# A change to a kernel

A Trainium2 kernel in raw Bass. Each change is traced through the code before it is run; then its result is given, and at the end why.

## The inputs

From the reference program:

~~~python
D_MODEL = 1024
BATCH = 1
SEQ = 1024
DEPTH = 1
DEC_BATCH = 8
DEC_SEQ = 1
PAST_LEN = 8192
PAGE_SIZE = 128
E_CONV = D_MODEL
E_POOL = D_MODEL
CONV_WIDTH = 31
CONV_BUF = CONV_WIDTH - 1
POOL_WINDOWS = (2, 4, 8, 16)
N_POOL_GROUPS = len(POOL_WINDOWS)
POOL_GROUP = E_POOL // N_POOL_GROUPS
POOL_BUF = max(POOL_WINDOWS) - 1
N_BRANCH = 2
D_IN = 3 * E_CONV + 2 * E_POOL + N_BRANCH * D_MODEL
RMS_EPS = 1e-6
LN_EPS = 1e-5
kernel_name = "conv_pool_gated_hybrid_step"
_drawn_inputs = setup_inputs
def setup_inputs(seed: int = 0) -> dict:
    key = jax.random.key(seed)
    ks = jax.random.split(key, 24)
    f32 = jnp.float32
    nrm = lambda k, s, sc: jax.random.normal(k, s, f32) * sc
    return {
        "x_prompt": nrm(ks[0], (BATCH, SEQ, D_MODEL), 1.0),
        "x_sample": nrm(ks[1], (DEC_BATCH, DEC_SEQ, D_MODEL), 1.0),
        "state_conv": nrm(ks[2], (DEPTH, DEC_BATCH, CONV_BUF, E_CONV), 1.0),
        "state_pool": nrm(ks[3], (DEPTH, DEC_BATCH, POOL_BUF, E_POOL), 1.0),
        "c_prompt": nrm(ks[4], (BATCH, D_MODEL), 1.0),
        "c_sample": nrm(ks[5], (DEC_BATCH, D_MODEL), 1.0),
        "w_ada": nrm(ks[6], (DEPTH, D_MODEL, 3 * D_MODEL), 0.5 * D_MODEL ** -0.5),
        "b_ada": nrm(ks[7], (DEPTH, 3 * D_MODEL), 0.01),
        "g_norm": 1.0 + nrm(ks[8], (DEPTH, D_MODEL), 0.02),
        "w_in": nrm(ks[9], (DEPTH, D_MODEL, D_IN), D_MODEL ** -0.5),
        "w_dw": nrm(ks[10], (DEPTH, CONV_WIDTH, E_CONV), CONV_WIDTH ** -0.5),
        "b_dw": nrm(ks[11], (DEPTH, E_CONV), 0.01),
        "ln_g": 1.0 + nrm(ks[12], (DEPTH, E_CONV), 0.02),
        "ln_b": nrm(ks[13], (DEPTH, E_CONV), 0.01),
        "w_a_out": nrm(ks[14], (DEPTH, E_CONV, D_MODEL), E_CONV ** -0.5),
        "w_grp": nrm(ks[15], (DEPTH, N_POOL_GROUPS, POOL_GROUP, POOL_GROUP), POOL_GROUP ** -0.5),
        "pool_scale": 1.0 + nrm(ks[16], (DEPTH, E_POOL), 0.1),
        "w_b_out": nrm(ks[17], (DEPTH, E_POOL, D_MODEL), E_POOL ** -0.5),
        "w_out": nrm(ks[18], (DEPTH, D_MODEL, D_MODEL), D_MODEL ** -0.5),
        "g_final": 1.0 + nrm(ks[19], (D_MODEL,), 0.02),
    }
def setup_inputs(seed=0):
    import zlib
    import numpy as np
    out = dict(_drawn_inputs(seed))
    spreads = {}
    factors = {'b_ada': 4.135,
     'g_norm': 2.839,
     'b_dw': 8.0,
     'ln_g': 8.0,
     'ln_b': 8.0,
     'pool_scale': 5.896,
     'g_final': 2.836}
    for name, (base, spread) in spreads.items():
        noise = np.random.default_rng([zlib.crc32(name.encode()), seed]).standard_normal(out[name].shape)
        drawn = base * np.exp(spread * noise) if base else spread * noise
        out[name] = __import__('jax').numpy.asarray(drawn.astype(out[name].dtype))
    for name, factor in factors.items():
        out[name] = (out[name] * factor).astype(out[name].dtype)
    return out
~~~

## The kernel

This version passes the check below. Parts that the changes do not touch are left out, as marked.

~~~python
from contextlib import ExitStack
import concourse.bass as bass
from concourse import mybir
F32 = mybir.dt.float32
F32R = mybir.dt.float32r
ACT = mybir.ActivationFunctionType
ALU = mybir.AluOpType
AX_X = mybir.AxisListType.X
P = 128
D = 1024
SEQ = 1024
NSAMP = 8
TOK = SEQ + NSAMP
CHUNKS = 3
CW = TOK // CHUNKS
KT = D // P
# ... lines 17 to 19 left out
POOL_MAX = 16
POOL_BUF = POOL_MAX - 1
DOUBLINGS = 4
NMOD = 1 + NSAMP
ADA_CHUNK = 512
ADA_BLOCKS = ADA_CHUNK // P
QUAD = 32
QUADS = P // QUAD
QCOLS = TOK // QUADS
TOKBS = 4
TOKB = CW // TOKBS
RMS_EPS = 1e-6
LN_EPS = 1e-5
HALF = TOK // 2
HALVES = (slice(0, HALF), slice(HALF, TOK))
QW = HALF // 2
KH = KT // 2
FORM_COLS = KH * P
FIRST_JOBS = [("glu_gate", 0), ("glu_gate", 1), ("glu_value", 0), ("glu_value", 1)]
JOB_B = len(FIRST_JOBS)
JOB_A = JOB_B + KT
JOB_OUT = JOB_A + KT
JOBS = JOB_OUT + KT
PAIR_ORDER = [
# ... lines 44 to 50 left out
N = len(PAIR_ORDER)
PAIR_OF = {pair: n for n, pair in enumerate(PAIR_ORDER)}
MIX_IN = {3: (0, 0), 4: (0, 1), 9: (1, 0), 10: (1, 1), 16: (2, 0), 17: (2, 1), 23: (3, 0), 24: (3, 1)}
# ... lines 54 to 59 stand in the diff
def item_table():
    items = [(form, 0) for form in ("P1", "P5", "P6", "P2", "P7")]
    for n in range(1, N):
# ... lines 63 to 65 left out
        else:
            items += [("P5", n), ("P2", n)]
    return items + [("P4", N - 1), ("P3", N - 1)]
# ... lines 69 to 74 stand in the diff
def act_output_table():
    done = {}
    for q, (form, n) in enumerate(ITEMS):
# ... lines 78 to 91 left out
        slot = AT["P3", PAIR_OF["pool_in", g]] + 2
# ... lines 93 to 112 left out
    form, n = ITEMS[slot - 1] if slot else ("", 0)
# ... lines 114 to 116 left out
    if form in ("P5", "P3"):
# ... lines 118 to 121 left out
    if slot in POOL_STEPS:
# ... lines 123 to 126 left out
    for slot in reversed(range(LAST)):
        lag[slot] = min(LAG, lag[slot + 1] + SLOT_COST - slot_cost(slot + 1))
    return lag
def tap_table():
    taps = {slot: [] for slot in range(LAST + 1)}
    lag = lag_table()
    clock, late, left, g, last_x = 0, 0, {0: 0, 1: 0}, -1, 1
    for slot in range(LAST + 1):
        clock = max(clock, late + slot * SLOT_COST) + slot_cost(slot)
        if slot in TAPS_FROM["P3"]:
            g += 1
            left[0] = CONV_W - 1
        if slot in TAPS_FROM["P4"]:
            left[1] = CONV_W - 1
        due = g + 1 < PAIRS and slot == AT["P5", PAIR_OF["glu_value", g + 1]]
        while left[0] + left[1]:
# ... lines 143 to 149 left out
            last_x = x
# ... lines 151 to 153 left out
    while left[0] + left[1]:
# ... lines 155 to 157 left out
        last_x = x
    late_taps = taps[LAST - 1][1:] + taps[LAST]
    taps[LAST - 1], taps[LAST] = taps[LAST - 1][:1], []
    return taps, late_taps + rest
TAPS, REST_TAPS = tap_table()
# ... lines 163 to 169 stand in the diff
POOL_STORE_AT = later("P3", "pool_in", 10)
# ... lines 171 to 179 left out
SUMS_0_AT = 5
SUMS_1_AT = 6
SPREAD_AT = 3
OUT_PARTS = [(0, 0, 4), (0, 4, KT), (1, 0, 4), (1, 4, KT), (2, 0, 2), (2, 2, 4), (2, 4, 6), (2, 6, KT)]
B_HI = [0, 1, 2, 3, 8, 9, 10, 11]
B_LO = [4, 5, 6, 7, 12, 13, 14, 15]
N_PAR = CONV_W + 2
N_POOLC = DOUBLINGS + 1 + 2 * POOL_MAX
def lo_count(s):
    return 2 + s + 1 if s < JOB_B else s + 1
def raw_count(s):
    return 16 * (s // 2 + 1) if s < JOB_B else 16 * (s // 2)
def build(nc, t):
    with ExitStack() as ctx:
        base = (nc.sbuf_base + 31) // 32 * 32
        def at(name, shape, dt, offset):
            return nc.alloc_sbuf_tensor_at(name, [P] + shape, dt, offset=offset)
        ROW = TOK * 4
        zone_h = base
        zone_g = zone_h + 2 * KT * ROW
        zone_b = zone_g + 2 * KT * ROW
        zone_rest = zone_b + KT * ROW + 448
        hr = at("hr", [2 * KT, TOK], F32R, zone_h)
        hf = at("hf", [2 * KT, TOK], F32, zone_h)
        gr = at("gr", [2 * KT, TOK], F32R, zone_g)
        gf = at("gf", [2 * KT, TOK], F32, zone_g)
        bf = at("bf", [KT, TOK], F32, zone_b)
# ... lines 207 to 211 left out
        def place(name, shape, dt):
            size = 4
            for n in shape:
                size *= n
            o = cursor[0]
            cursor[0] += (size + 31) // 32 * 32
            return at(name, shape, dt, o)
# ... lines 219 to 226 left out
        w_raw = place("w_raw", [2, KT * P], F32)
        raw_at = zone_rest
        raw4 = at("raw4", [4, FORM_COLS], F32, raw_at)
# ... lines 230 to 232 left out
        w_hi = at("w_hi", [2, KT * P], F32R, pool_at)
        w_lo = at("w_lo", [2, KT * P], F32R, pool_at + 2 * KT * P * 4)
        row_mean = place("row_mean", [TOK], F32)
        stage_lo = place("stage_lo", [2, TOK], F32)
        stage_hi = place("stage_hi", [2, TOK], F32)
        pool_s1 = place("pool_s1", [POOL_MAX + SEQ], F32)
# ... lines 239 to 249 left out
        eye = place("eye", [P], F32)
        tok_rstd = place("tok_rstd", [CHUNKS * TOKBS], F32)
# ... lines 252 to 261 stand in the diff
        row_rstd = stage_hi[:, 1, :]
        full_a = stage_hi[:, 1, :]
        G_NORM, LN_G, LN_B, G_FINAL = range(4)
        ps8 = ctx.enter_context(nc.psum_tensor("ps8", [P, 8, 512], F32))
# ... lines 266 to 269 left out
        def bank_a(n):
            return ps8[:, n % 2 * 2:n % 2 * 2 + 2, 0:QW]
        bank_b = ps8[:, 4:6, 0:QW]
        bank_c = ps8[:, 6:8, 0:QW]
        def halves(ap):
            return ap.rearrange("p (c t) -> p c t", c=2)
        def row_of(n, x):
# ... lines 277 to 279 left out
            if kind == "glu_value":
                return conv_u[:, x, CONV_BUF:CONV_BUF + TOK]
# ... lines 282 to 288 stand in the diff
                return w_hi[:, s, cols_], w_lo[:, s, cols_]
            if q < 2:
                cols_ = slice(q * FORM_COLS, (q + 1) * FORM_COLS)
                return w_hi[:, 0, cols_], w_lo[:, 0, cols_]
            return hr[:, q % 4, HALF:HALF + FORM_COLS], hr[:, KT + q % 4, HALF:HALF + FORM_COLS]
# ... lines 294 to 300 left out
        def cols(c):
            return slice(c * CW, (c + 1) * CW)
        def sem(name):
            return ctx.enter_context(nc.semaphore(name))
# ... lines 305 to 310 left out
        raw_full = [sem("raw_full0"), sem("raw_full1")]
        first_half_loaded = [sem("first_half_loaded0"), sem("first_half_loaded1")]
        raw_loaded = [sem(f"raw_loaded{i}") for i in range(4)]
# ... lines 314 to 317 left out
        y_loaded = [sem(f"y_loaded{i}") for i in range(4)]
        siluz_loaded = sem("siluz_loaded")
        siga_loaded = [sem("siga_loaded0"), sem("siga_loaded1")]
        xres_loaded = [sem("xres_loaded0"), sem("xres_loaded1")]
        stage_free = [sem(f"stage_free{i}") for i in range(4)]
        y_free = sem("y_free")
        conv_state_stored = sem("conv_state_stored")
        pool_state_stored = sem("pool_state_stored")
# ... lines 326 to 345 left out
        t_summed = sem("t_summed")
        t_hi_done = sem("t_hi_done")
        t_lo_done = sem("t_lo_done")
# ... lines 349 to 351 left out
        gate_ready = sem("gate_ready")
        w_hi_done = sem("w_hi_done")
        w_lo_done = sem("w_lo_done")
        pe_done = sem("pe_done")
# ... lines 356 to 358 left out
        sum_added = [sem("sum_added0"), sem("sum_added1")]
        item_hi = sem("item_hi")
        item_lo = sem("item_lo")
        item_done = sem("item_done")
        seeded = sem("seeded")
        u2_ready = sem("u2_ready")
        u3_ready = sem("u3_ready")
        c11_out = sem("c11_out")
        c12_out = sem("c12_out")
        c21_out = sem("c21_out")
        c22_out = sem("c22_out")
# ... lines 370 to 375 left out
        dve_evac = sem("dve_evac")
# ... lines 377 to 398 left out
        m_lo_done = sem("m_lo_done")
# ... lines 400 to 405 stand in the diff
        f_spread = sem("f_spread")
# ... lines 407 to 411 left out
        def _(sp):
# ... lines 413 to 506 left out
            def load_main(s):
                if s < JOB_B + 4:
                    sp.wait_ge(item_lo, LAST + 4)
                else:
                    sp.wait_ge(w_lo_done, lo_count(s - 2))
                sp.dma_start(w_raw[:, s % 2, :], t["w_main"][MAIN_B + s - JOB_B]).then_inc(raw_full[s % 2], 16)
# ... lines 513 to 537 left out
            sp.wait_ge(pe_done, JOB_A)
# ... lines 539 to 541 left out
            sp.dma_start(gf[:, KT + 2:2 * KT, :], t["sig_a"][:, 2:KT]).then_inc(siga_loaded[1], 16)
            load_main(JOB_A + 3)
# ... lines 544 to 557 stand in the diff
            sp.wait_ge(out_stored, 16 * len(OUT_PARTS))
# ... lines 559 to 565 stand in the diff
            return t["w_sums"][2 * c:2 * c + 2, n].rearrange("a p c -> p a c")
        @block.gpsimd
        def _(pool):
# ... lines 569 to 573 left out
            def add_row(r):
                pool.wait_ge(y_free, 16 * (r // 2 + 1))
                if r:
                    pool.wait_ge(mean_added, 16 * r)
                pool.dma_start(row_mean[:], t["y_conv"][:, r, :], accum_op=ALU.add).then_inc(mean_added, 16)
            def sum_phase(c, k):
# ... lines 580 to 598 left out
                if k == 3:
                    pool.wait_ge(copied, copies + 16)
                    pool.dma_start(s2, a11, accum_op=ALU.add).then_inc(added, 16)
# ... lines 602 to 604 left out
                if k == 5:
# ... lines 606 to 621 stand in the diff
                quad = slice(k % QUADS * QUAD, (k % QUADS + 1) * QUAD)
                return nc.tensor.matmul(bank[quad, :], c_act[:, k, :], w[:, k, :], start=(k < QUADS), stop=(k >= KT - QUADS),
                                        tile_position=(0, k % QUADS * QUAD))
            def modulation_turn(bank, rows):
                for j in range(ADA_BLOCKS):
                    last = nc.tensor.matmul(bank[:, j * NMOD:(j + 1) * NMOD], rows[:, j * P:(j + 1) * P], pick[:], start=True, stop=True)
# ... lines 628 to 726 left out
            def block_product(q, bank, x_hi, x_lo, n_k=KH, start=False):
                wh, wl = ring(q)
                for k in range(n_k):
                    w_cols = slice(k * P, (k + 1) * P)
                    for c in range(2):
                        t_cols = slice(c * QW, (c + 1) * QW)
                        nc.tensor.matmul(bank[:, c, :], wh[:, w_cols], x_hi[:, k, t_cols], start=start and k == 0, stop=False,
                                         skip_group_check=True)
                        nc.tensor.matmul(bank[:, c, :], wh[:, w_cols], x_lo[:, k, t_cols], start=False, stop=False,
                                         skip_group_check=True)
                    for c in range(2):
                        t_cols = slice(c * QW, (c + 1) * QW)
                        last = nc.tensor.matmul(bank[:, c, :], wl[:, w_cols], x_hi[:, k, t_cols], start=False, stop=(k == n_k - 1),
                                                skip_group_check=True)
                return last
# ... lines 742 to 813 left out
            def job_pairs(first, count, hi, lo):
                for s in range(first, first + count):
                    pe.wait_ge(w_lo_done, lo_count(s))
                    pe.wait_ge(dve_evac, s - 1 - JOB_B)
                    job(s % 2, hi, lo)
# ... lines 819 to 845 left out
            def single(s, hi, lo, before_k=None):
                pe.wait_ge(w_lo_done, lo_count(s))
                pe.wait_ge(dve_evac, s - 1 - JOB_B)
                job(s % 2, hi, lo, before_k=before_k)
            def gate_chunk(n):
                pe.wait_ge(gate_loaded, 16 * (n + 1))
                for k in range(KT):
                    last = modulation_product(aux[:, n, :], k, gate_raw)
# ... lines 854 to 865 left out
            single(JOB_A + 5, a_hi, a_lo)
# ... lines 867 to 874 stand in the diff
                        t0 = c * CW + b * TOKB
                        last = nc.tensor.matmul(aux[0:TOKB, c % 2, b:b + 1], row[:, t0:t0 + TOKB], ones[:, 0:1],
                                                start=(n == 0), stop=(n == len(rows) - 1))
                last.then_inc(f_var_done, 1)
            def spread(c):
                pe.wait_ge(f_inverse_ready, c)
                for b in range(TOKBS):
                    column = tok_rstd[0:TOKB, c * TOKBS + b:c * TOKBS + b + 1]
                    last = nc.tensor.matmul(aux[:, c % 2, b * TOKB:(b + 1) * TOKB], column.broadcast_to([TOKB, P]),
# ... lines 884 to 915 stand in the diff
            def split_hi(slot, n, loaded):
                act.wait_ge(raw_full[slot], loaded)
                nc.scalar.activation(w_hi[:, slot, 0:n], w_raw[:, slot, 0:n], ACT.Copy).then_inc(w_hi_done, 1)
# ... lines 919 to 983 left out
            def item_split(q):
                n = item_columns(q)
                if q < 2:
                    act.wait_ge(pe_done, 3)
                elif q < 6:
# ... lines 989 to 998 stand in the diff
                evac_first(s)
            for form in ("P6", "P7", "P5", "P4"):
                act.wait_ge(t_summed, 3 if form == "P6" else 4)
                nc.scalar.activation(tr[:, T_OF[form], 0], tf[:, T_OF[form], 1], ACT.Copy).then_inc(t_hi_done, 1)
# ... lines 1003 to 1037 left out
            for slot in range(1, LAST + 1):
# ... lines 1039 to 1077 left out
                if slot in POOL_HI_AT:
                    g, x = POOL_HI_AT[slot]
                    act.wait_ge(p_ready, 2 * g + x + 1)
# ... lines 1081 to 1087 stand in the diff
                    act.dma_start(sum_output(c, 2), a21).then_inc(sum_first[(c - 2) % 6], 16)
                if slot == LAST - 2:
# ... lines 1090 to 1094 left out
            c12_function(N - 1)
            store_tile(N - 1, 0)
# ... lines 1097 to 1103 stand in the diff
            for c in range(CHUNKS):
                act.wait_ge(mean_done, c + 1)
                nc.scalar.activation(row_mean[:, cols(c)], aux[:, c % 2, 0:CW], ACT.Copy).then_inc(mean_ready, 1)
            for e in range(KT):
# ... lines 1108 to 1110 left out
                nc.scalar.activation(hf[:, e, :], bf[:, e, :], ACT.Square).then_inc(y_squared, 1)
# ... lines 1112 to 1130 left out
            for m in range(KT):
                if m in (3, 4):
                    n = m - 3
                    act.wait_ge(gate_done, n + 1)
                    nc.scalar.activation(gate_rows[:], aux[:, n, :], ACT.Copy).then_inc(gate_rows_ready, 1)
# ... lines 1136 to 1153 stand in the diff
                else:
# ... lines 1155 to 1157 left out
        def _(dve):
            v = nc.vector
            links = [0]
            def link(ins):
                links[0] += 1
                ins.then_inc(dve_chain, 1)
                dve.wait_ge(dve_chain, links[0])
# ... lines 1165 to 1245 left out
            def first_value(x):
                s = 2 + x
                dve.wait_ge(pe_done, s + 1)
                dve.wait_ge(act_evac, x + 1)
                v.tensor_tensor(by_chunk(conv_u[:, x, CONV_BUF:CONV_BUF + TOK]), ps_job(s), by_chunk(stage_hi[:, x, :]), ALU.mult).then_inc(glu_evac, 1)
                dve.wait_ge(glu_evac, x + 1)
                state_column("glu_value", 0, x)
            def item_lo_part(q):
# ... lines 1254 to 1260 stand in the diff
                    dve.wait_ge(conv_state_stored, 32 * g)
# ... lines 1262 to 1266 left out
                if kind in STORED and n != STORES[0]:
                    dve.wait_ge(stage_free[2 + x], 16 * STORES.index(n))
            def results(slot):
                form, n = ITEMS[slot - 1]
                kind, g = PAIR_ORDER[n]
                first, second = HALVES
# ... lines 1273 to 1413 left out
                b_split_lo(e)
# ... lines 1415 to 1421 stand in the diff
                dve.wait_ge(pe_done, s + 1)
                dve.wait_ge(sigb_loaded[m // 2], 16)
                row = hf[:, KT + m, :]
                v.tensor_tensor(by_chunk(row), ps_job(s), by_chunk(row), ALU.mult).then_inc(dve_evac, 1)
# ... lines 1426 to 1462 left out
            for m in range(KT):
# ... lines 1464 to 1472 left out
                v.tensor_tensor(gr[:, KT + m, :], m_row, gr[:, m, :].bitcast(F32), ALU.subtract).then_inc(m_lo_done, 1)
                if m in (4, 5):
                    n = m - 4
                    dve.wait_ge(gate_turned, n + 1)
                    v.tensor_tensor(mod[:, 4 + n, :, :], aux[:, n, 0:ADA_BLOCKS * NMOD].rearrange("p (j n) -> p j n", j=ADA_BLOCKS),
                                    wide(ada_b[:, 4 + n, :], NMOD), ALU.add).then_inc(gate_ready, 1)
            def new_x(m, c0, c1):
                gate = mod[:, 4 + m // 4, m % 4, :]
# ... lines 1481 to 1512 stand in the diff
                dve.wait_ge(f_std_ready, c + 1)
# ... lines 1514 to 1516 left out
            def norm(rstd):
                c, m0, m1 = next(parts)
# ... lines 1519 to 1541 stand in the diff
            for _ in range(4):
                norm(aux[:, 0, 0:CW])
def kernel(**inputs):
# ... lines 1545 to 1595 left out
    for k, shape in outs.items():
# ... lines 1597 to 1603 stand in the diff
        return x.transpose(2, 1, 0).reshape(x.shape[2], D)
# ... lines 1605 to 1610 left out
~~~

## The check

Each version is built for the chip and then run in the instruction-level simulator with its race detector on. The run must end, and the outputs must be finite and agree with the reference within bounds. A version can fail by a data race, a semaphore race, a deadlock, NaN or inf, wrong values, a read of memory that it has not written, or a refusal by the build. The simulator fills memory that was never written with NaN and refuses most reads of bytes that still belong to an earlier tile.

## Change 1, to the kernel above

~~~diff
--- before.py
+++ after.py
@@ -54,6 +54,13 @@
 FIRST_PAIR_BLOCK = len(FIRST_JOBS)
 MAIN_B = FIRST_PAIR_BLOCK + 2 * N
 MIX_WIDTH = 2 * P
+SUM_CHUNKS = N // 2 + 1
+OUT_A, OUT_B = N, N + 1
+OUT_TILE = {OUT_A: 2, OUT_B: 4}
+OUT_ITEMS = [("P1", OUT_A), ("P1", OUT_B), ("P6", OUT_A), ("P2", OUT_A), ("P7", OUT_A), ("P5", OUT_A), ("P4", OUT_A), ("P3", OUT_A),
+             ("P6", OUT_B), ("P2", OUT_B), ("P7", OUT_B), ("P5", OUT_B), ("P4", OUT_B), ("P3", OUT_B)]
+OUT_AT = {item: i for i, item in enumerate(OUT_ITEMS)}
+FIRST_STRASSEN = JOB_OUT + 2
 STORED = {"conv_z": "silu_z", "merge_a": "sig_a", "merge_b": "sig_b"}
 STORES = [n for n, (kind, _) in enumerate(PAIR_ORDER) if kind in STORED]
 W_IN_PART = {"glu_value": 0, "glu_gate": 1, "conv_z": 2, "pool_in": 3, "pool_z": 4, "merge_a": 5, "merge_b": 6}
@@ -69,6 +76,9 @@
 ITEMS = item_table()
 LAST = len(ITEMS)
 AT = {item: q for q, item in enumerate(ITEMS)}
+OUT_LAST = LAST + len(OUT_ITEMS)
+OUT_SPLIT = LAST + 4
+OUT_T_LO = ["P6", "P7", "P5", "P4"]
 SUM_OF = {"P5": 0, "P6": 1, "P7": 2, "P3": 3}
 SUMS_ADDED = {"P5": 32, "P7": 32, "P6": 48, "P3": 64}
 T_OF = {"P6": 0, "P7": 1, "P5": 2, "P4": 3}
@@ -163,7 +173,7 @@
 Y_STORE_AT = {max(slot for slot in TAPS if (g, 0) in TAPS[slot] or (g, 1) in TAPS[slot]) + 7: g for g in range(PAIRS - 1)}
 def later(form, kind, slots):
     return {(AT[form, PAIR_OF[kind, g]] if (kind, g) in PAIR_OF else 0) + slots: g for g in range(PAIRS)}
-MEAN_AT = {3 * 9 + 1: 0, 3 * 9 + 2: 1, 3 * 12 + 1: 2, 3 * 12 + 2: 3}
+MEAN_AT = {3 * 9 + 1: 0, 3 * 9 + 2: 1, 3 * 12 + 1: 2, 3 * 12 + 2: 3, 3 * 13 + 1: 4, 3 * 13 + 2: 5}
 TAP0_AT = {GV_AT[form][g] + 2: (g, x) for g in range(PAIRS) for x, form in enumerate(("P3", "P4")) if (g, x) != (0, 0)}
 CONV_STORE_AT = later("P3", "glu_value", 9)
 CONV_EXT_AT = later("P4", "glu_value", 14)
@@ -252,10 +262,15 @@
         mod = place("mod", [6, ADA_BLOCKS, NMOD], F32)
         ones = place("ones", [P], F32)
         eps = place("eps", [3], F32)
+        minus_gate = place("minus_gate", [2, ADA_BLOCKS], F32)
         assert cursor[0] <= nc.sbuf_usable_end, (cursor[0], nc.sbuf_usable_end)
         ada_rows = at("ada_rows", [2, ADA_CHUNK], F32, zone_h + (2 * KT - 2) * ROW)
         gate_raw = at("gate_raw", [KT, ADA_CHUNK], F32, zone_g + 4 * ROW)
         gate_rows = at("gate_rows", [ADA_CHUNK], F32, ext_at)
+        out_tr = [at("out_tr_h", [2, 2, KH, HALF], F32R, zone_h), at("out_tr_b", [2, 2, KH, HALF], F32R, zone_b)]
+        out_tf = [at("out_tf_h", [2, 2, KH, HALF], F32, zone_h), at("out_tf_b", [2, 2, KH, HALF], F32, zone_b)]
+        u2_out, u3_out = row_mean[:, 0:HALF], row_mean[:, HALF:TOK]
+        sq_tile = pool_s1[:, 0:TOK]
         stage = [stage_lo[:, 0, :], stage_lo[:, 1, :], stage_hi[:, 0, :], stage_hi[:, 1, :]]
         sq_sum = stage_hi[:, 0, :]
         x_rstd = stage_hi[:, 0, 0:QCOLS]
@@ -282,7 +297,22 @@
             if kind == "pool_in":
                 return pool_u[:, x, POOL_MAX:POOL_MAX + TOK]
             return stage_lo[:, x, :] if kind == "pool_z" else stage_hi[:, x, :]
+        def out_t(form, part, full=False):
+            j = T_OF[form]
+            return (out_tf if full else out_tr)[j // 2][:, j % 2, part]
+        def x_res(m):
+            return stage_lo[:, m % 2, :] if m < KT - 2 else hf[:, m - (KT - 2), :]
+        def raw_slot(q):
+            return (q - OUT_SPLIT) % 4 if q >= OUT_SPLIT else q % 4
+        def raw_landed(q):
+            if q < OUT_SPLIT:
+                return 16 * (q // 4 + 1)
+            return 16 * (len(range(raw_slot(q), OUT_SPLIT, 4)) + (q - OUT_SPLIT) // 4 + 1)
         def ring(q):
+            if q >= OUT_SPLIT:
+                s, half = raw_slot(q) // 2, raw_slot(q) % 2
+                cols_ = slice(half * FORM_COLS, (half + 1) * FORM_COLS)
+                return w_hi[:, s, cols_], w_lo[:, s, cols_]
             if q >= LAST:
                 s, half = (q - LAST) % 2, (q - LAST) // 2
                 cols_ = slice(half * FORM_COLS, (half + 1) * FORM_COLS)
@@ -400,6 +430,7 @@
         x_new_ready = sem("x_new_ready")
         x_new_squared = sem("x_new_squared")
         x_new_summed = sem("x_new_summed")
+        x_new_added = sem("x_new_added")
         f_var_done = sem("f_var_done")
         f_std_ready = sem("f_std_ready")
         f_inverse_ready = sem("f_inverse_ready")
@@ -544,14 +575,49 @@
             load_main(JOB_A + 4)
             sp.wait_ge(gate_done, 1)
             sp.dma_start(gate_raw[:], t["w_ada"][5]).then_inc(gate_loaded, 16)
-            for s in range(JOB_A + 5, JOB_OUT + 3):
+            for s in range(JOB_A + 5, FIRST_STRASSEN):
                 load_main(s)
-            sp.wait_ge(pe_done, JOB_OUT)
-            sp.dma_start(hf[:, 0:2, :], t["x_t"][:, 0:2]).then_inc(xres_loaded[0], 16)
-            load_main(JOB_OUT + 3)
-            sp.dma_start(hf[:, 2:KT, :], t["x_t"][:, 2:KT]).then_inc(xres_loaded[1], 16)
-            for s in range(JOB_OUT + 4, JOBS):
-                load_main(s)
+            def load_x(m):
+                sp.dma_start(x_res(m), t["x_t"][:, m]).then_inc(xres_loaded[m % 2], 16)
+            def load_out_item(i):
+                form, n = OUT_ITEMS[i]
+                if i < 4:
+                    sp.wait_ge(w_lo_done, lo_count(JOB_OUT + i // 2))
+                else:
+                    sp.wait_ge(item_lo, OUT_SPLIT + i - 3)
+                tile = MAIN_B + 2 * KT + OUT_TILE[n]
+                q = OUT_SPLIT + i
+                if form == "P1":
+                    source = t["w_main"][tile][:, lower]
+                elif form == "P2":
+                    source = t["w_main"][tile][:, upper]
+                elif form == "P4":
+                    source = t["w_main"][tile + 1][:, upper]
+                else:
+                    sp.wait_ge(sum_added[n // 2 % 2], 64 * (n // 4) + SUMS_ADDED[form])
+                    source = t["w_sums"][n, SUM_OF[form]]
+                sp.dma_start(raw4[:, raw_slot(q), :], source).then_inc(raw_loaded[raw_slot(q)], 16)
+            load_x(0)
+            load_x(1)
+            for i in range(4):
+                load_out_item(i)
+            sp.wait_ge(x_new_ready, 1)
+            load_x(2)
+            sp.wait_ge(x_new_ready, 2)
+            load_x(3)
+            for i in range(4, len(OUT_ITEMS)):
+                load_out_item(i)
+            sp.wait_ge(x_new_ready, 3)
+            load_x(5)
+            sp.wait_ge(x_new_ready, 4)
+            load_x(4)
+            sp.wait_ge(item_lo, OUT_SPLIT + 12)
+            sp.dma_start(w_raw[:, 1, :], t["w_main"][MAIN_B + JOBS - 1 - JOB_B]).then_inc(raw_full[1], 16)
+            sp.wait_ge(item_done, LAST + OUT_AT["P6", OUT_B] + 1)
+            load_x(6)
+            load_x(7)
+            sp.wait_ge(item_lo, OUT_SPLIT + 14)
+            sp.dma_start(w_raw[:, 0, :], t["w_main"][MAIN_B + JOBS - 2 - JOB_B]).then_inc(raw_full[0], 16)
             for n, (c, m0, m1) in enumerate(OUT_PARTS):
                 sp.wait_ge(y_out_ready, n + 1)
                 sp.dma_start(t["y"][:, m0:m1, cols(c)], hf[:, KT + m0:KT + m1, cols(c)]).then_inc(out_stored, 16)
@@ -559,7 +625,7 @@
             sp.wait_ge(conv_state_stored, 32 * PAIRS)
             sp.wait_ge(pool_state_stored, 32 * PAIRS)
         def sum_inputs(c):
-            first = FIRST_PAIR_BLOCK + 4 * c
+            first = FIRST_PAIR_BLOCK + 4 * c if c < N // 2 else MAIN_B + 2 * KT + OUT_TILE[OUT_A]
             tiles0, tiles1 = (t["w_main"][first + x:first + 4:2].rearrange("a p c -> p a c") for x in range(2))
             return tiles0[:, :, 0:FORM_COLS], tiles0[:, :, FORM_COLS:], tiles1[:, :, 0:FORM_COLS], tiles1[:, :, FORM_COLS:]
         def sum_output(c, n):
@@ -606,16 +672,14 @@
                     pool.wait_ge(copied, copies + 32)
                     pool.dma_start(s4, a12, accum_op=ALU.add).then_inc(added, 16)
             pool.wait_ge(ada_loaded[3][1], 16)
-            for step in range(3 * (N // 2) + 3):
+            for step in range(3 * SUM_CHUNKS + 3):
                 c, k = step // 3, step % 3
                 if c >= 1:
                     sum_phase(c - 1, 3 + k)
-                if c < N // 2:
+                if c < SUM_CHUNKS:
                     sum_phase(c, k)
                 if step in MEAN_AT:
                     add_row(MEAN_AT[step])
-            for r in range(4, 6):
-                add_row(r)
         @block.tensor
         def _(pe):
             def modulation_product(bank, k, w):
@@ -867,8 +931,34 @@
             job_pairs(JOB_A + 6, 2, a_hi, a_lo)
             m_hi, m_lo = [gr[:, k, :] for k in range(KT)], [gr[:, KT + k, :] for k in range(KT)]
             single(JOB_OUT, m_hi, m_lo, before_k=lambda k: pe.wait_ge(m_lo_done, k + 1))
-            job_pairs(JOB_OUT + 1, 4, m_hi, m_lo)
-            single(JOB_OUT + 5, m_hi, m_lo)
+            single(JOB_OUT + 1, m_hi, m_lo)
+            def out_t_product(i, bank, form, n, start=False):
+                if n == OUT_A:
+                    pe.wait_ge(t_lo_done, 4 + OUT_T_LO.index(form) + 1)
+                block_product(OUT_SPLIT + i, bank, out_t(form, 0), out_t(form, 1), start=start).then_inc(item_done, 1)
+            for i, (form, n) in enumerate(OUT_ITEMS):
+                pe.wait_ge(item_lo, OUT_SPLIT + i + 1)
+                if form == "P1":
+                    pe.wait_ge(dve_evac, FIRST_STRASSEN - 1 + (n - OUT_A) - JOB_B)
+                    block_product(OUT_SPLIT + i, bank_a(n), gr[:, 0:KH, HALVES[0]], gr[:, KT:KT + KH, HALVES[0]], start=True).then_inc(item_done, 1)
+                if form == "P2":
+                    pe.wait_ge(seeded, n + 1)
+                    block_product(OUT_SPLIT + i, bank_b, gr[:, KH:KT, HALVES[0]], gr[:, KT + KH:2 * KT, HALVES[0]]).then_inc(item_done, 1)
+                if form == "P3":
+                    pe.wait_ge(c22_out, n + 1)
+                    block_product(OUT_SPLIT + i, bank_c, gr[:, KH:KT, HALVES[1]], gr[:, KT + KH:2 * KT, HALVES[1]]).then_inc(item_done, 1)
+                if form == "P6":
+                    pe.wait_ge(seeded, n + 1)
+                    out_t_product(i, bank_a(n), form, n)
+                if form == "P7":
+                    pe.wait_ge(u2_ready, n + 1)
+                    out_t_product(i, bank_a(n), form, n)
+                if form == "P4":
+                    pe.wait_ge(u3_ready, n + 1)
+                    out_t_product(i, bank_a(n), form, n)
+                if form == "P5":
+                    pe.wait_ge(c12_out, n)
+                    out_t_product(i, bank_c, form, n, start=True)
             def token_columns(c, rows):
                 for b in range(TOKBS):
                     for n, row in enumerate(rows):
@@ -884,32 +974,36 @@
                                             eye[0:TOKB, 0:TOKB], start=True, stop=True)
                 last.then_inc(f_spread, 1)
             def last_product(c, s, after_k={}):
-                if c == 0:
-                    pe.wait_ge(w_lo_done, lo_count(s))
-                    pe.wait_ge(dve_evac, s - 1 - JOB_B)
                 for k in range(KT):
+                    if c == 0 and s == JOBS - 1 and k == 0:
+                        pe.wait_ge(w_lo_done, lo_count(FIRST_STRASSEN))
+                        pe.wait_ge(c21_out, OUT_B + 1)
+                        pe.wait_ge(c11_out, OUT_B + 1)
+                    if c == 0 and s == JOBS - 2 and k in (0, KH):
+                        pe.wait_ge(w_lo_done, lo_count(FIRST_STRASSEN + 1 + k // KH))
                     last = k_step(s % 2, k, slice(k * P, (k + 1) * P), m_hi[k], m_lo[k], KT, chunks=[c])
                     if k in after_k:
                         after_k[k]()
                 last.then_inc(pe_done, 1)
             def sums_0():
+                pe.wait_ge(c12_out, OUT_B + 1)
                 pe.wait_ge(x_new_summed, 1)
                 token_sums(aux[:, 0, 0:CW], sq_sum[:, cols(0)], f_var_done)
             def sums_1():
                 pe.wait_ge(x_new_summed, 2)
                 token_columns(1, [sq_sum])
+            last_product(0, JOBS - 1)
             last_product(0, JOBS - 2)
-            last_product(0, JOBS - 1)
-            last_product(1, JOBS - 2, {SUMS_0_AT: sums_0})
-            last_product(1, JOBS - 1)
-            last_product(2, JOBS - 2, {SUMS_1_AT: sums_1})
-            last_product(2, JOBS - 1, {SPREAD_AT: lambda: spread(1)})
+            last_product(1, JOBS - 1, {SUMS_0_AT: sums_0})
+            last_product(1, JOBS - 2)
+            last_product(2, JOBS - 1, {SUMS_1_AT: sums_1})
+            last_product(2, JOBS - 2, {SPREAD_AT: lambda: spread(1)})
             pe.wait_ge(x_new_ready, KT)
             keep_warm(WARM_FINAL)
             pe.wait_ge(f_std_ready, 1)
             pe.wait_ge(x_new_summed, 3)
             pe.wait_ge(x_new_squared, KT - 2 + 2 * CHUNKS)
-            token_columns(2, [sq_sum, bf[:, KT - 1, :]])
+            token_columns(2, [sq_sum, bf[:, KT - 2, :]])
             spread(2)
         @block.scalar
         def _(act):
@@ -989,10 +1083,14 @@
                     act.wait_ge(pe_done, 4)
                 elif q < LAST:
                     act.wait_ge(item_done, q - 3)
+                elif q < OUT_SPLIT:
+                    act.wait_ge(item_done, AT["MIX", max(MIX_IN)] + 1)
+                elif q < OUT_SPLIT + 4:
+                    act.wait_ge(pe_done, JOB_OUT + (q - OUT_SPLIT) // 2 + 1)
                 else:
-                    act.wait_ge(item_done, AT["MIX", max(MIX_IN)] + 1)
-                act.wait_ge(raw_loaded[q % 4], 16 * (q // 4 + 1))
-                nc.scalar.activation(ring(q)[0][:, 0:n], raw4[:, q % 4, 0:n], ACT.Copy).then_inc(item_hi, 1)
+                    act.wait_ge(item_done, LAST + q - OUT_SPLIT - 3)
+                act.wait_ge(raw_loaded[raw_slot(q)], raw_landed(q))
+                nc.scalar.activation(ring(q)[0][:, 0:n], raw4[:, raw_slot(q), 0:n], ACT.Copy).then_inc(item_hi, 1)
             for s in range(2):
                 act.wait_ge(pe_done, s + 1)
                 split_hi(s, KT * P, raw_count(s + 2))
@@ -1081,7 +1179,7 @@
                     nc.scalar.activation(pool_p[:, x, :], sig[:, x, :], ACT.Copy).then_inc(p_hi_done, 1)
                 if slot in TAP0_AT:
                     tap0(*TAP0_AT[slot])
-                if form == "P1" and n % 2 == 0 and n // 2 + 2 < N // 2:
+                if form == "P1" and n % 2 == 0 and n // 2 + 2 < SUM_CHUNKS:
                     c = n // 2 + 2
                     a21 = sum_inputs(c)[2]
                     act.dma_start(sum_output(c, 0), a21).then_inc(sum_first[(c - 2) % 6], 16)
@@ -1097,7 +1195,7 @@
             for e in range(3, KT):
                 b_split_hi(e)
             def split_for(s):
-                if s + 2 < JOBS:
+                if s + 2 < FIRST_STRASSEN:
                     act.wait_ge(pe_done, s + 1)
                     split_hi(s % 2, KT * P, raw_count(s + 2))
             split_for(JOB_B)
@@ -1136,18 +1234,72 @@
                 split_for(JOB_A + m)
                 act.wait_ge(m_full, m + 1)
                 nc.scalar.activation(gr[:, m, :], hf[:, KT + m, :], ACT.Copy).then_inc(m_hi_done, 1)
-            def final_square(n, m, t0, t1):
+            def final_square(n, m, t0, t1, square):
                 row = hf[:, KT + m, t0:t1]
                 act.wait_ge(x_new_ready, n + 1)
-                nc.scalar.activation(bf[:, m, t0:t1], row, ACT.Square).then_inc(x_new_squared, 1)
+                nc.scalar.activation(square, row, ACT.Square).then_inc(x_new_squared, 1)
                 act.wait_ge(x_new_squared, n + 1)
                 nc.scalar.activation(row, row, ACT.Copy, scale=vecs[:, G_FINAL, m:m + 1]).then_inc(x_new_scaled, 1)
-            for m in range(KT - 2):
-                split_for(JOB_OUT + m)
-                final_square(m, m, 0, TOK)
+            def tile_square(n, m):
+                if n >= 2:
+                    act.wait_ge(x_new_added, n - 1)
+                final_square(n, m, 0, TOK, sq_tile if n else sq_sum)
+            def out_t_hi(form, count):
+                act.wait_ge(t_summed, 4 + count)
+                nc.scalar.activation(out_t(form, 0), out_t(form, 1, full=True), ACT.Copy).then_inc(t_hi_done, 1)
+            def out_seed(n):
+                act.wait_ge(item_done, LAST + OUT_AT["P1", n] + 1)
+                if n == OUT_A:
+                    act.wait_ge(dve_evac, FIRST_STRASSEN - JOB_B)
+                else:
+                    act.wait_ge(c11_out, n)
+                nc.scalar.activation(bank_b, bank_a(n), ACT.Copy).then_inc(seeded, 1)
+            def last_hi(slot, n, items):
+                act.wait_ge(item_done, LAST + items)
+                act.wait_ge(raw_full[slot], raw_count(FIRST_STRASSEN + slot))
+                nc.scalar.activation(w_hi[:, slot, n], w_raw[:, slot, n], ACT.Copy).then_inc(w_hi_done, 1)
+            out_t_hi("P5", 1)
+            out_t_hi("P7", 2)
+            item_split(OUT_SPLIT)
+            item_split(OUT_SPLIT + 1)
+            out_t_hi("P6", 3)
+            out_t_hi("P4", 4)
+            tile_square(0, 0)
+            item_split(OUT_SPLIT + 2)
+            item_split(OUT_SPLIT + 3)
+            out_seed(OUT_A)
+            tile_square(1, 1)
+            for i, (form, n) in enumerate(OUT_ITEMS):
+                act.wait_ge(item_done, LAST + i + 1)
+                if form == "P6":
+                    if n == OUT_B:
+                        act.wait_ge(c12_out, n)
+                    nc.scalar.activation(halves(u2_out), bank_a(n), ACT.Copy).then_inc(u2_ready, 1)
+                if form == "P7":
+                    if n == OUT_B:
+                        act.wait_ge(c22_out, n)
+                    nc.scalar.activation(halves(u3_out), bank_a(n), ACT.Copy).then_inc(u3_ready, 1)
+                if (form, n) == ("P2", OUT_A):
+                    out_seed(OUT_B)
+                if i + 4 < len(OUT_ITEMS):
+                    item_split(OUT_SPLIT + i + 4)
+                if (form, n) == ("P3", OUT_A):
+                    tile_square(2, 3)
+                if (form, n) == ("P2", OUT_B):
+                    tile_square(3, 2)
+                if (form, n) == ("P5", OUT_B):
+                    last_hi(1, slice(0, KT * P), 12)
+                if (form, n) == ("P4", OUT_B):
+                    last_hi(0, slice(0, FORM_COLS), 13)
+                if (form, n) == ("P3", OUT_B):
+                    last_hi(0, slice(FORM_COLS, KT * P), 14)
+            tile_square(4, 5)
+            tile_square(5, 4)
             for c in range(CHUNKS):
                 for j in range(2):
-                    final_square(KT - 2 + 2 * c + j, KT - 2 + j, c * CW, (c + 1) * CW)
+                    m = KT - 1 - j
+                    t0, t1 = c * CW, (c + 1) * CW
+                    final_square(KT - 2 + 2 * c + j, m, t0, t1, bf[:, m, t0:t1])
                 act.wait_ge(f_var_done, c + 1)
                 if c == 0:
                     nc.scalar.activation(row_rstd[:, cols(c)], aux[:, 0, 0:CW], ACT.Sqrt, bias=eps[:, 0:1]).then_inc(f_std_ready, 1)
@@ -1254,7 +1406,7 @@
                 n = item_columns(q)
                 dve.wait_ge(item_hi, q + 1)
                 hi, lo = ring(q)
-                v.tensor_tensor(lo[:, 0:n], raw4[:, q % 4, 0:n], hi[:, 0:n].bitcast(F32), ALU.subtract).then_inc(item_lo, 1)
+                v.tensor_tensor(lo[:, 0:n], raw4[:, raw_slot(q), 0:n], hi[:, 0:n].bitcast(F32), ALU.subtract).then_inc(item_lo, 1)
             def row_free(n, x):
                 kind, g = PAIR_ORDER[n]
                 if kind == "glu_value" and g:
@@ -1415,7 +1567,7 @@
             row_add(0)
             row_add(1)
             def split_for(s):
-                if s + 2 < JOBS:
+                if s + 2 < FIRST_STRASSEN:
                     split_lo(s % 2, KT * P, lo_count(s + 2))
             def merge_b(m):
                 s = JOB_B + m
@@ -1481,32 +1633,116 @@
                 for c in range(c0, c1):
                     w = min(CW, SEQ - c * CW)
                     last = v.scalar_tensor_tensor(out=hf[:, KT + m, c * CW:c * CW + w], in0=ps[:, (JOB_OUT + m) % 2, c, 0:w],
-                                                  scalar=gate[:, 0:1], in1=hf[:, m, c * CW:c * CW + w], op0=ALU.mult, op1=ALU.add)
+                                                  scalar=gate[:, 0:1], in1=x_res(m)[:, c * CW:c * CW + w], op0=ALU.mult, op1=ALU.add)
                 if c1 == CHUNKS:
                     xs = hf[:, KT + m, SEQ:TOK]
                     link(v.tensor_tensor(xs, ps[:, (JOB_OUT + m) % 2, CHUNKS - 1, CW - NSAMP:CW], gate[:, 1:NMOD], ALU.mult))
-                    last = v.tensor_tensor(xs, xs, hf[:, m, SEQ:TOK], ALU.add)
+                    last = v.tensor_tensor(xs, xs, x_res(m)[:, SEQ:TOK], ALU.add)
                 return last
-            dve.wait_ge(gate_ready, 2)
-            for m in range(KT - 2):
+            def out_t_lo(form, count):
+                dve.wait_ge(t_hi_done, 4 + count)
+                v.tensor_tensor(out_t(form, 1), out_t(form, 1, full=True), out_t(form, 0).bitcast(F32), ALU.subtract).then_inc(t_lo_done, 1)
+            def plain_x(m):
                 dve.wait_ge(pe_done, JOB_OUT + m + 1)
-                dve.wait_ge(xres_loaded[min(m // 2, 1)], 16)
+                dve.wait_ge(xres_loaded[m], 16)
                 link(new_x(m, 0, CHUNKS))
                 dve.sem_inc(dve_evac, 1)
                 dve.sem_inc(x_new_ready, 1)
-                split_for(JOB_OUT + m)
-                if m >= 1:
-                    dve.wait_ge(x_new_squared, m + 1)
-                    link(v.tensor_tensor(sq_sum, bf[:, 0, :] if m == 1 else sq_sum, bf[:, m, :], ALU.add))
-            def last_x(c, m):
-                n = 2 * c + m - (KT - 2)
-                dve.wait_ge(pe_done, JOBS - 2 + n + 1)
+            def add_square(n):
+                dve.wait_ge(x_new_squared, n + 1)
+                link(v.tensor_tensor(sq_sum, sq_sum, sq_tile, ALU.add))
+                dve.sem_inc(x_new_added, 1)
+            def second_half(m):
+                gate = mod[:, 4 + m // 4, m % 4, :]
+                xp, xs = (hf[:, KT + m, cols_] for cols_ in (slice(HALF, SEQ), slice(SEQ, TOK)))
+                v.scalar_tensor_tensor(out=xp, in0=xp, scalar=gate[:, 0:1], in1=x_res(m)[:, HALF:SEQ], op0=ALU.mult, op1=ALU.add)
+                link(v.tensor_tensor(xs, xs, gate[:, 1:NMOD], ALU.mult))
+                link(v.tensor_tensor(xs, xs, x_res(m)[:, SEQ:TOK], ALU.add))
+            def out_result(i):
+                form, n = OUT_ITEMS[i]
+                m = OUT_TILE[n]
+                landed = 16 * (m // 2 + 1)
+                first, second = HALVES
+                if form not in ("P2", "P5", "P4", "P3"):
+                    return
+                dve.wait_ge(item_done, LAST + i + 1)
+                if form == "P2":
+                    dve.wait_ge(xres_loaded[0], landed)
+                    v.scalar_tensor_tensor(out=halves(hf[:, KT + m, first]), in0=bank_b, scalar=mod[:, 4 + m // 4, m % 4, 0:1],
+                                           in1=halves(x_res(m)[:, first]), op0=ALU.mult, op1=ALU.add).then_inc(c11_out, 1)
+                if form == "P5":
+                    dve.wait_ge(u3_ready, n + 1)
+                    v.scalar_tensor_tensor(out=halves(hf[:, KT + m + 1, second]), in0=bank_c, scalar=-1.0, in1=halves(u3_out),
+                                           op0=ALU.mult, op1=ALU.subtract).then_inc(c22_out, 1)
+                    dve.wait_ge(c22_out, n + 1)
+                    dve.wait_ge(xres_loaded[1], landed)
+                    second_half(m + 1)
+                if form == "P4":
+                    link(v.scalar_tensor_tensor(out=halves(hf[:, KT + m + 1, first]), in0=bank_a(n),
+                                                scalar=minus_gate[:, (m + 1) // 4, (m + 1) % 4:(m + 1) % 4 + 1],
+                                                in1=halves(x_res(m + 1)[:, first]), op0=ALU.mult, op1=ALU.add))
+                    dve.sem_inc(c21_out, 1)
+                    dve.sem_inc(x_new_ready, 1)
+                if form == "P3":
+                    dve.wait_ge(u2_ready, n + 1)
+                    v.tensor_tensor(halves(hf[:, KT + m, second]), bank_c, halves(u2_out), ALU.add).then_inc(c12_out, 1)
+                    dve.wait_ge(c12_out, n + 1)
+                    second_half(m)
+                    dve.sem_inc(x_new_ready, 1)
+            def last_lo(slot, n, count):
+                dve.wait_ge(w_hi_done, count)
+                v.tensor_tensor(w_lo[:, slot, n], w_raw[:, slot, n], w_hi[:, slot, n].bitcast(F32), ALU.subtract).then_inc(w_lo_done, 1)
+            ot1, ot2, ot3, ot4 = (out_t(form, 1, full=True) for form in ("P5", "P6", "P7", "P4"))
+            m_rows = hf[:, KT:2 * KT, :]
+            link(v.tensor_tensor(ot1, m_rows[:, 0:KH, HALVES[0]], m_rows[:, 0:KH, HALVES[1]], ALU.subtract))
+            dve.sem_inc(t_summed, 1)
+            link(v.tensor_tensor(ot3, m_rows[:, KH:KT, HALVES[1]], m_rows[:, 0:KH, HALVES[1]], ALU.subtract))
+            dve.sem_inc(t_summed, 1)
+            dve.wait_ge(gate_ready, 2)
+            v.tensor_scalar(minus_gate[:], mod[:, 4:6, :, 0], -1.0, None, ALU.mult)
+            plain_x(0)
+            item_lo_part(OUT_SPLIT)
+            item_lo_part(OUT_SPLIT + 1)
+            link(v.scalar_tensor_tensor(out=ot2, in0=ot1, scalar=-1.0, in1=m_rows[:, KH:KT, HALVES[1]], op0=ALU.mult, op1=ALU.subtract))
+            dve.sem_inc(t_summed, 1)
+            link(v.scalar_tensor_tensor(out=ot4, in0=ot2, scalar=-1.0, in1=m_rows[:, KH:KT, HALVES[0]], op0=ALU.mult, op1=ALU.subtract))
+            dve.sem_inc(t_summed, 1)
+            out_t_lo("P6", 3)
+            plain_x(1)
+            item_lo_part(OUT_SPLIT + 2)
+            item_lo_part(OUT_SPLIT + 3)
+            out_t_lo("P7", 2)
+            out_t_lo("P5", 1)
+            add_square(1)
+            for i in range(len(OUT_ITEMS)):
+                out_result(i)
+                if i + 4 < len(OUT_ITEMS):
+                    item_lo_part(OUT_SPLIT + i + 4)
+                if i == 0:
+                    out_t_lo("P4", 4)
+                if OUT_ITEMS[i] == ("P6", OUT_B):
+                    add_square(2)
+                if OUT_ITEMS[i] == ("P7", OUT_B):
+                    add_square(3)
+                if OUT_ITEMS[i] == ("P5", OUT_B):
+                    last_lo(1, slice(0, KT * P), lo_count(FIRST_STRASSEN))
+                if OUT_ITEMS[i] == ("P4", OUT_B):
+                    last_lo(0, slice(0, FORM_COLS), lo_count(FIRST_STRASSEN + 1))
+                if OUT_ITEMS[i] == ("P3", OUT_B):
+                    last_lo(0, slice(FORM_COLS, KT * P), lo_count(FIRST_STRASSEN + 2))
+            add_square(4)
+            add_square(5)
+            def last_x(c, j):
+                n = 2 * c + j
+                m = KT - 1 - j
+                dve.wait_ge(pe_done, FIRST_STRASSEN + n + 1)
+                dve.wait_ge(xres_loaded[m % 2], 64)
                 new_x(m, c, c + 1).then_inc(x_new_ready, 1)
             def last_sum(c, tiles):
-                for m in tiles:
-                    dve.wait_ge(x_new_squared, 2 * c + m + 1)
-                    ins = v.tensor_tensor(sq_sum[:, cols(c)], sq_sum[:, cols(c)], bf[:, m, cols(c)], ALU.add)
-                    if m != tiles[-1]:
+                for j in tiles:
+                    dve.wait_ge(x_new_squared, KT - 2 + 2 * c + j + 1)
+                    ins = v.tensor_tensor(sq_sum[:, cols(c)], sq_sum[:, cols(c)], bf[:, KT - 1 - j, cols(c)], ALU.add)
+                    if j != tiles[-1]:
                         link(ins)
                 ins.then_inc(x_new_summed, 1)
             def inverse(c):
@@ -1519,23 +1755,23 @@
                 dve.wait_ge(x_new_scaled, KT + 2 * c)
                 rows = hf[:, KT + m0:KT + m1, cols(c)]
                 v.tensor_tensor(rows, rows, rstd.unsqueeze(1).broadcast_to([P, m1 - m0, CW]), ALU.mult).then_inc(y_out_ready, 1)
-            last_two = [KT - 2, KT - 1]
-            last_x(0, KT - 2)
-            last_x(0, KT - 1)
+            last_two = [0, 1]
+            last_x(0, 0)
+            last_x(0, 1)
             last_sum(0, last_two)
             dve.wait_ge(f_std_ready, 1)
             link(v.reciprocal(row_rstd[:, cols(0)], row_rstd[:, cols(0)]))
-            last_x(1, KT - 2)
+            last_x(1, 0)
             norm(row_rstd[:, cols(0)])
-            last_x(1, KT - 1)
+            last_x(1, 1)
             last_sum(1, last_two)
             norm(row_rstd[:, cols(0)])
-            last_x(2, KT - 2)
+            last_x(2, 0)
             inverse(1)
-            last_sum(2, [KT - 2])
+            last_sum(2, [0])
             dve.wait_ge(f_spread, 1)
             norm(aux[:, 1, 0:CW])
-            last_x(2, KT - 1)
+            last_x(2, 1)
             norm(aux[:, 1, 0:CW])
             inverse(2)
             dve.wait_ge(f_spread, 2)
@@ -1597,7 +1833,7 @@
         t[k] = nc.dram_tensor(k, shape, F32, kind="ExternalOutput").ap()
     for k in ("y_conv", "sig_a", "sig_b", "silu_z", "b"):
         t[k] = nc.dram_tensor(k, [P, KT, TOK], F32, kind="Internal").ap()
-    t["w_sums"] = nc.dram_tensor("w_sums", [N, 4, P, FORM_COLS], F32, kind="Internal").ap()
+    t["w_sums"] = nc.dram_tensor("w_sums", [N + 2, 4, P, FORM_COLS], F32, kind="Internal").ap()
     build(nc, t)
     r = run_bass_kernel_spmd(nc, [sent], core_ids=[0]).results[0]
     def rows(x):
~~~

### Trace

1. The diff, hunk by hunk.
 - Constants: `SUM_CHUNKS`, `OUT_A = N`, `OUT_B = N + 1`, 14 `OUT_ITEMS`, `FIRST_STRASSEN = JOB_OUT + 2` = 22 (JOB_B 4, JOB_A 12, JOB_OUT 20, JOBS 28). `OUT_SPLIT = LAST + 4`.
 - `MEAN_AT` takes rows 4 and 5 at steps 40 and 41.
 - Buffers: `minus_gate`; `out_tr`/`out_tf` over `zone_h` and `zone_b`; `u2_out`/`u3_out` in `row_mean`; `sq_tile` in `pool_s1`; `x_res` in `stage_lo` or `hf` rows 0 and 1.
 - `raw_slot`, `raw_landed`, `ring`: a new four-slot ring. New semaphore `x_new_added`.
 - SP: loads of x, of output items and of the last two weights, on `xres_loaded`, `raw_loaded`, `raw_full`.
 - Pool: one more sum chunk; the tail `add_row` loop goes.
 - PE: two plain output jobs, 14 block products, last products with tile 7 first.
 - ACT and DVE: splits, seeds, evacuations, squares. DRAM: `w_sums` grows to `N + 2`.

2. Shapes. One `out_tr` is 2·2·4·516·4 = 33024 bytes, eight rows of 1032 fp32. P6 covers `hf` rows 0–3 (hi 0–1, lo 2–3), P7 rows 4–7; P5 covers `bf` rows 0–3, P4 rows 4–7. The full values go in part 1 and are later replaced by the low part. DVE writes them after its m loop, which needs job JOB_A+7, so the earlier products have ended. `minus_gate` adds 32 bytes.

3. Algebra. ot1 = B11−B12, ot2 = −(ot1+B22), ot3 = B22−B12, ot4 = −ot2−B21. With the lower weight tile taken as negated, `bank_a` ends at −C21, which `minus_gate` corrects, and P5 writes `-bank_c - u3`, the real C22. P3 adds `u2`. Signs agree, given that the sums only add.

4. Are the old m rows overwritten too soon? `plain_x(0)` writes `hf` row 8 after ot1 and ot3 are linked. ot2 and ot4 then read rows 12–15 only, which are still intact. `t_summed` order P5, P7, P6, P4 gives 5..8; the ACT waits match. `t_lo_done` order P6, P7, P5, P4 matches `OUT_T_LO`.

5. Ring. Items 0,1 take `w_raw` slot 0 after `w_lo_done` 21, items 2,3 slot 1 after 22. For i ≥ 4 the load waits `item_lo` for i−4, and the hi split waits `item_done` for i−4. `raw_landed` counts earlier loads per slot, so the changed phase is covered. The last weights: slot 1 is free after items 10 and 11 (`item_lo` +12, `item_done` +12), slot 0 after items 12 and 13. `raw_count(22)` and `raw_count(23)` are both 176, against 160 after jobs 20 and 21.

6. Banks. N is 26 if the pair list has all kinds but the first gate and value. OUT_A then uses banks 0–1, OUT_B banks 2–3, `bank_b` 4–5, `bank_c` 6–7. P1 waits `dve_evac` 17 for A and 18 for B, and the seed waits 18. `bank_b` for B waits `c11_out` 27. Last products wait `c21_out` and `c11_out` 28; `sums_0` waits `c12_out` 28 before reusing bank 6. P6, P7 and P4 start only after the ACT copies (`seeded`, `u2_ready`, `u3_ready`). The `ps` layout is left out.

7. Sums. Chunk 13 writes `w_sums` rows 26 and 27 from tiles 2,4 and 3,5. The load waits `sum_added[1]` at 64·6 plus the form's share, matching the six earlier odd chunks. Does `add_row(4)` at step 40 hold phase 5 of chunk 12? It waits `y_free` 48; the deciding slots are left out, and no cycle is visible.

8. Squares. Tile 0 goes straight to `sq_sum`; tiles 1–5 share `sq_tile`. Tile 3's square (n=2) waits `x_new_added` 1; DVE adds 2 and 3 at P6B and P7B. ACT reaches those squares at items 7 and 9, before DVE needs them. No cycle.

9. `xres_loaded`, even index. `load_x(0)` takes it to 16. `load_x(2)` follows `x_new_ready` 1, which follows the wait for 16. `load_x(4)` follows `x_new_ready` 4, after P2A waited for 32. So far one load is in flight at a time. What lets `load_x(6)` issue? Only `item_lo, OUT_SPLIT + 12` and `item_done, LAST + OUT_AT["P6", OUT_B] + 1`.

10. Does either imply that `load_x(4)` landed? Item 11's low part is done by DVE in loop turn 7, just after P3A's `x_new_ready` 4. P6B is item 8; PE gates it by `item_lo`, `seeded` 28 and T data, none from x tile 4. The first reader is P2B, DVE turn 9: `dve.wait_ge(xres_loaded[0], landed)` with landed 16·(4//2+1) = 48. SP can therefore issue `load_x(6)` while `load_x(4)` is in flight, and both add 16 to the same semaphore.

11. The Trainium skill states that when two DMAs in flight share a semaphore, the later one's early engine completions can fill the earlier one's count, and that issuing both from one engine gives no FIFO completion. The wait for 48 can thus be met partly by tile 6's increments. P2B would then read stale `stage_lo[0]`.

12. Odd index: `load_x(5)` is first waited for at P5B, turn 11 (`xres_loaded[1]` ≥ 48). `load_x(7)` issues right after `load_x(6)`, behind the same two waits. The same ambiguity exists there. The earlier pair, 3 then 5, is ordered, since `x_new_ready` 3 follows P5A's wait for 32.

13. Memory of tiles 6 and 7: `hf` rows 0 and 1 are P6's high part, last read by P6B, so the `item_done` wait protects the bytes. That wait protects only the bytes and leaves the count open. The waits for 64 in `last_x` are totals and are sound.

14. Remaining places. `last_x` uses `pe_done` 23+n, and bank slot 27%2 = 1 for tile 7. `token_columns(2)` reads `bf` row 6, matching j = 1. `lo_count` 23, 24, 25 match the three final splits. `w_raw` slot order is right.

15. Weighing: data layout, algebra, banks and ring counts hold on the printed lines. The one fault found is the two `xres_loaded` waits for 48, which increments of `load_x(6)` and `load_x(7)` can help to meet. Ordinary timing may still return right values, but nothing orders those increments after the waits. The forecast is a report of a semaphore race.

Verdict before the run: it fails with a semaphore race (chance of passing: 27 in 100).

### Result

The version failed with a semaphore race.

~~~text
SemaphoreRace: DVE (I-12010) waits for semaphore $143 xres_loaded0 >= 48, which can be met by SP (I-793) (incremented it to 48) and also by SP (I-797) (incremented it to 64): on hardware the wait may pass after either.
~~~

## Trying a fix

Steps 10 and 11 found this fault: I-12010 is P2B's wait for 48, I-793 fits `load_x(4)`, and I-797 fits `load_x(6)`. Step 12's odd-index case needs the same cure: each later load must follow the earlier count's first reader.

~~~diff
--- before.py
+++ after.py
@@ -615,5 +615,7 @@
             sp.dma_start(w_raw[:, 1, :], t["w_main"][MAIN_B + JOBS - 1 - JOB_B]).then_inc(raw_full[1], 16)
             sp.wait_ge(item_done, LAST + OUT_AT["P6", OUT_B] + 1)
+            sp.wait_ge(c11_out, OUT_B + 1)
             load_x(6)
+            sp.wait_ge(x_new_ready, 5)
             load_x(7)
             sp.wait_ge(item_lo, OUT_SPLIT + 14)
~~~

P2B raises `c11_out` to 28 after its wait for 48; P4B raises `x_new_ready` to 5 after P5B's wait. Both loads then follow the counts they could disturb. The new risk is a deadlock: P2B, P5B and P4B need neither tile 6 nor 7 nor the last slot-0 weights, and the slot-1 weights are issued earlier, so none is visible. A second hidden fault in left-out lines remains possible. Chance of passing: 76 in 100.

The patched version passed the check.

The run confirms that these two waits satisfy the simulator's check, though the version was not run on a chip. They cure the fault, and the odd-index wait was never tested alone. The try's "must follow the earlier count's first reader" is too strict: a load that is ordered after the increments which the wait counts would be safe too. Tile 6 no longer loads beside tile 4, and tile 7 now loads after tiles 4 and 5. The last slot-0 weights, issued after them on SP, now also wait for `x_new_ready` 5, which their own buffer does not need. The forecast's 28 assumes N = 26, which rests on left-out lines.

## Why change 1 failed

The deciding rule: a DMA's increment that a `>=` wait did not count must be ordered after the wait, or after the increments that the wait counted. The Trainium skill gives the chip's reason: a DMA's engines finish independently, and one issuing engine gives no FIFO completion. A chip could read a stale `stage_lo` row; not run. Before the change each `xres_loaded` semaphore had one DMA and a wait for 16, so nothing could mix.

The trace in hindsight. Steps 9 to 11 decided it, naming the very semaphore and value in the message. Step 12's odd twin, `load_x(5)` against `load_x(7)` at P5 of OUT_B, was not reported; the patch orders tile 7 as well, so the patched version lacks it.



Step 3's weight signs and adding sums, step 6's N = 26 and its `ps` and `aux` layouts, and step 7's `add_row` order rest on left-out lines. The patched version passed with these lines unchanged, so none of them makes a fault in the simulator; the pass does not itself show that N is 26. Step 3's negation has to be read as part of the algebra: with sums that only add, `bank_a` ends at −C21 when the lower weight tile is stored as it is, and would end at C21 if it were stored negated.

To carry over. When a change puts several DMA loads on one counting semaphore, check for each intermediate wait that every later load on that semaphore is ordered after the wait, or after the increments that the wait counts; a wait that frees the destination bytes does not by itself do this.
